# A change to a kernel

A Trainium2 kernel in Tile. Each change is traced through the code before it is run; then its result is given, and at the end why.

## The inputs

From the reference program:

~~~python
D_MODEL = 1024
BATCH = 1
SEQ = 1024
DEPTH = 1
SSM_WIDTH = D_MODEL // 2
SSM_GROUP = 16
SSM_GROUPS = SSM_WIDTH // SSM_GROUP
SSM_STATE = 64
DT_MIN = 1e-3
DT_MAX = 1e-1
CONV_CH = D_MODEL // 2
CONV_K = 3
HEAD_DIM = 64
N_HEADS = (D_MODEL // 2) // HEAD_DIM
N_KV_HEADS = 2
GQA = N_HEADS // N_KV_HEADS
ATTN_WIDTH = N_HEADS * HEAD_DIM
KV_WIDTH = N_KV_HEADS * HEAD_DIM
CMP_BLOCK = 32
SEL_BLOCK = 64
N_SELECT = 16
WINDOW = 512
CMP_HIDDEN = 256
Q_CHUNK = 64
FORCE_SCORE = 1e4
NSA_BRANCHES = 3
MIX_BRANCHES = 3
D_FF = -(-8 * D_MODEL // (3 * 256)) * 256
RMS_EPS = 1e-6
IN_WIDTH = SSM_WIDTH + 3 * CONV_CH + ATTN_WIDTH + 6 * KV_WIDTH + N_HEADS * NSA_BRANCHES + MIX_BRANCHES * D_MODEL
kernel_name = 'hybrid_s5_conv_nsa_gated_trunk'
_drawn_inputs = setup_inputs
def setup_inputs(seed: int = 0) -> dict:
    key = jax.random.key(seed)
    ks = jax.random.split(key, 24)
    f32 = jnp.float32
    nl, G, P, H = DEPTH, SSM_GROUPS, SSM_STATE, SSM_GROUP
    def nrm(k, shape, scale):
        return scale * jax.random.normal(k, shape, f32)
    return {
        'x': nrm(ks[0], (BATCH, SEQ, D_MODEL), 1.0),
        'mix_norm_g': 1.0 + nrm(ks[1], (nl, D_MODEL), 0.02),
        'w_in': nrm(ks[2], (nl, D_MODEL, IN_WIDTH), D_MODEL ** -0.5),
        'ssm_lam_re': -0.5 + nrm(ks[3], (nl, G, P), 0.01),
        'ssm_lam_im': jnp.pi * jnp.arange(P, dtype=f32) + nrm(ks[4], (nl, G, P), 0.01),
        'ssm_b_re': nrm(ks[5], (nl, G, P, H), (2 * H) ** -0.5),
        'ssm_b_im': nrm(ks[6], (nl, G, P, H), (2 * H) ** -0.5),
        'ssm_c_re': nrm(ks[7], (nl, G, H, P), 0.5 ** 0.5),
        'ssm_c_im': nrm(ks[8], (nl, G, H, P), 0.5 ** 0.5),
        'ssm_d': nrm(ks[9], (nl, SSM_WIDTH), 1.0),
        'ssm_log_dt': jax.random.uniform(ks[10], (nl, G), f32, float(np.log(DT_MIN)), float(np.log(DT_MAX))),
        'ssm_w_glu': nrm(ks[11], (nl, SSM_WIDTH, 2 * D_MODEL), SSM_WIDTH ** -0.5),
        'conv_w': nrm(ks[12], (nl, CONV_K, CONV_CH), CONV_K ** -0.5),
        'conv_w_out': nrm(ks[13], (nl, CONV_CH, D_MODEL), CONV_CH ** -0.5),
        'q_norm_g': 1.0 + nrm(ks[14], (nl, HEAD_DIM), 0.02),
        'k_norm_g': 1.0 + nrm(ks[15], (nl, NSA_BRANCHES, HEAD_DIM), 0.02),
        'cmp_pe': nrm(ks[16], (nl, 2, CMP_BLOCK, HEAD_DIM), 0.1),
        'cmp_w1': nrm(ks[17], (nl, 2, CMP_BLOCK * HEAD_DIM, CMP_HIDDEN), (CMP_BLOCK * HEAD_DIM) ** -0.5),
        'cmp_w2': nrm(ks[18], (nl, 2, CMP_HIDDEN, HEAD_DIM), CMP_HIDDEN ** -0.5),
        'nsa_w_o': nrm(ks[19], (nl, ATTN_WIDTH, D_MODEL), ATTN_WIDTH ** -0.5),
        'w_out': nrm(ks[20], (nl, D_MODEL, D_MODEL), D_MODEL ** -0.5),
        'ffn_norm_g': 1.0 + nrm(ks[21], (nl, D_MODEL), 0.02),
        'ffn_w_gate_up': nrm(ks[22], (nl, D_MODEL, 2 * D_FF), D_MODEL ** -0.5),
        'ffn_w_down': nrm(ks[23], (nl, D_FF, D_MODEL), D_FF ** -0.5),
    }
def setup_inputs(seed=0):
    import zlib
    import numpy as np
    out = dict(_drawn_inputs(seed))
    spreads = {}
    factors = {'mix_norm_g': 2.788,
     'ssm_lam_re': 200.0,
     'q_norm_g': 23.174,
     'k_norm_g': 23.972,
     'cmp_pe': 10.303,
     'ffn_norm_g': 11.93,
     'ssm_lam_im': 37.272,
     'ssm_b_re': 50.728,
     'ssm_b_im': 50.808,
     'ssm_c_re': 50.056,
     'ssm_c_im': 50.088,
     'ssm_log_dt': 38.408}
    for name, (base, spread) in spreads.items():
        noise = np.random.default_rng([zlib.crc32(name.encode()), seed]).standard_normal(out[name].shape)
        drawn = base * np.exp(spread * noise) if base else spread * noise
        out[name] = jnp.asarray(drawn.astype(out[name].dtype))
    for name, factor in factors.items():
        out[name] = (out[name] * factor).astype(out[name].dtype)
    return out
~~~

## The kernel

This version passes the check below. Parts that the changes do not touch are left out, as marked.

~~~python
from contextlib import ExitStack
import concourse.bass as bass
import concourse.tile as tile
from concourse import mybir
from concourse._compat import with_exitstack
from concourse.masks import make_identity
F32 = mybir.dt.float32
F32R = mybir.dt.float32r
I32 = mybir.dt.int32
AF = mybir.ActivationFunctionType
OP = mybir.AluOpType
AX = mybir.AxisListType
P = 128
S = 1024
D = 1024
NT = S // P
KD = D // P
HALF = 512
EPS = 1e-6
BIG = 1e30
C_U, C_B, C_C, C_X, C_Q = 0, 512, 1024, 1536, 2048
# ... lines 22 to 28 stand in the diff
        self.ctx, self.tc, self.nc = ctx, tc, tc.nc
        self.i, self.out, self.dbg = ins, out, dbg
        self.pool = ctx.enter_context(tc.tile_pool(name="pages", bufs=1))
        self.psum = ctx.enter_context(tc.tile_pool(name="psum", bufs=1, space=bass.MemoryType.PSUM))
        self.dram = ctx.enter_context(tc.tile_pool(name="spill", bufs=1, space=bass.MemoryType.DRAM))
    N_PAGES = 42
    N_HALF = 12
    def page(self, name, dt=F32):
        return self.pool.tile([P, 1024], dt, tag="pg", name=name, bufs=self.N_PAGES)
    def half(self, name, dt=F32):
        return self.pool.tile([P, 512], dt, tag="hp", name=name, bufs=self.N_HALF)
    def const(self, name, shape, dt=F32):
        return self.pool.tile(shape, dt, tag=name, name=name, bufs=1)
    def acc(self, name="acc"):
        return self.psum.tile([P, 512], F32, tag="acc", name=name, bufs=2)
    def wide(self, name="wide"):
        return self.psum.tile([P, 1024], F32, tag="wide", name=name, bufs=2)
    def pt(self, name="pt"):
        return self.psum.tile([P, 512], F32, tag="pt", name=name, bufs=1)
    def ob(self, name="ob"):
        return self.psum.tile([P, 512], F32, tag="ob", name=name, bufs=1)
    def split(self, hi, lo, src, lo_engine=None):
        self.nc.scalar.activation(hi, src, AF.Copy)
        (lo_engine or self.nc.vector).tensor_tensor(lo, src, hi.bitcast(F32), op=OP.subtract)
    def split_scaled(self, hi, lo, src, g):
        self.nc.scalar.activation(hi, src, AF.Identity, scale=g)
        self.nc.vector.scalar_tensor_tensor(lo, src, g, hi.bitcast(F32), op0=OP.mult, op1=OP.subtract)
    def stream(self, specs):
        self.specs, self.raw, self.parts = list(specs), {}, {}
        self.at = 0
        for n in range(self.AHEAD):
            self._fetch(n)
    AHEAD = 2
    LOOK = 1
    lo_pool = False
    def _fetch(self, n):
        if n >= len(self.specs) or n in self.raw:
            return
# ... lines 67 to 82 stand in the diff
            self._split(n + m)
        self.at += 1
        r = self.parts[n]
        self.parts[n] = None
        return r
    def cols(self, w, k0, nk, c0, nc_):
# ... lines 89 to 94 stand in the diff
        mh, ml = m
        n = len(ks)
        for j, k in enumerate(ks):
            self.nc.tensor.matmul(out, hi(k), mh(k), start=start and j == 0, stop=False)
            yield
            self.nc.tensor.matmul(out, hi(k), ml(k), start=False, stop=False)
            yield
            self.nc.tensor.matmul(out, lo(k), mh(k), start=False, stop=stop and j == n - 1)
            yield
    def run(self, g):
        for _ in g:
            pass
    def fill(self, n):
        if self.filler is None:
            return
        for _ in range(n):
            try:
                next(self.filler)
            except StopIteration:
# ... lines 114 to 135 stand in the diff
        ld = self.const("ld", [P, 2])
        nc.sync.dma_start(ld[R_DT:R_DT + 16, :], i["ssm_log_dt"][0].rearrange("(a g) -> a g", g=2))
# ... lines 138 to 144 stand in the diff
        self.qg = self.const("qg", [P, 1])
        nc.vector.tensor_scalar(self.qg, self.par[:, R_QG:R_QG + 1], 0.125, None, op0=OP.mult)
    def masks(self):
        nc = self.nc
        self.maskd = self.const("maskd", [P, P])
        self.maske = self.const("maske", [P, P])
# ... lines 151 to 153 left out
        nc.vector.tensor_scalar(self.maske, io[:, :P], 0.0, -BIG, op0=OP.is_le, op1=OP.mult)
        self.seen = self.const("seen", [P, NT, 32])
        self.hide = self.const("hide", [P, NT, 32])
        ic = io[:, 128:384].rearrange("p (t c) -> p t c", t=NT)
# ... lines 158 to 189 stand in the diff
            x = self.page("x")
            self.nc.sync.dma_start(x, self.i["x"][0, t * P:(t + 1) * P, :])
            r.append(x)
        return r
# ... lines 194 to 212 stand in the diff
            for k in range(KD):
                a, b = A[k // 4], B[k // 3]
                ca, cb = slice((k % 4) * 256, (k % 4) * 256 + 256), slice((k % 3) * 280, (k % 3) * 280 + 280)
                for e, (st, m) in enumerate(((self.hh, 0), (self.hh, 1), (self.hl, 0))):
                    f, l = k == 0 and e == 0, k == KD - 1 and e == 2
                    nc.tensor.matmul(ps[:, 0:256], st[k][:, tok], a[m][:, ca], start=f, stop=l)
                    nc.tensor.matmul(ps[:, 512:792], st[k][:, tok], b[m][:, cb], start=f, stop=l)
            v = ps.rearrange("p (b c) -> p b c", b=2)
            kr = self.kraw[t // 4][:, t % 4]
            nc.scalar.activation(kr.rearrange("p (b c) -> p b c", b=2), v[:, :, 0:128], AF.Copy)
            nc.vector.tensor_copy(self.G[:, t], ps[:, 768:792])
            for br in range(2):
                vv = v[:, br, 128:256].rearrange("p (g d) -> p g d", g=2)
                dst = self.V[br][t // 4][:, t % 4]
                nc.scalar.activation(dst[:, :, 0:64], vv, AF.Copy)
                nc.vector.tensor_tensor(dst[:, :, 64:128], vv, dst[:, :, 0:64].bitcast(F32), op=OP.subtract)
# ... lines 229 to 243 stand in the diff
    def k_stacks(self, h):
        nc = self.nc
        if h == 0:
            self.KS = [[(self.page("kh", F32R), self.page("kl", F32R)) for _ in range(2)] for _ in range(2)]
        t4 = slice(4 * h, 4 * h + 4)
        self.rstd(self.ssk[:, t4])
        kr = self.kraw[h].rearrange("p t (n d) -> p (t n) d", d=64)
        rs = self.ssk[:, t4].rearrange("p t n -> p (t n)")
        kd = []
        for half in range(2):
            o = self.page("kd").rearrange("p (n r d) -> p n r d", r=2, d=64)
            for r in range(2):
                nc.vector.tensor_tensor(o[:, :, r], kr[:, half * 8:half * 8 + 8],
                                        rs[:, half * 8:half * 8 + 8, None].to_broadcast([P, 8, 64]), op=OP.mult)
            kd.append(o)
        for br in range(2):
            for kv in range(2):
                ps = self.pt()
                for j in range(4):
                    n = j * 4 + br * 2 + kv
                    src = kd[n // 8][:, n % 8].rearrange("p r d -> p (r d)")
                    nc.tensor.transpose(ps[:, j * P:(j + 1) * P], src, self.ident)
                hi, lo = self.KS[br][kv]
                s = slice(h * HALF, h * HALF + HALF)
                self.split_scaled(hi[:, s], lo[:, s], ps, self.par[:, R_KG + 1 + br:R_KG + 2 + br])
                self.fill(8)
    def q_rows(self):
        nc = self.nc
        W = [self.weights() for _ in range(4)]
        self.q, self.ssq = [], self.const("ssq", [P, NT, 8])
        for t in range(NT):
            ps = self.acc()
            tok = slice(t * P, (t + 1) * P)
            yield from self.prod(ps, (lambda k: self.hh[k][:, tok], lambda k: self.hl[k][:, tok]),
                                 (lambda k: W[k // 2][0][:, (k % 2) * 512:(k % 2) * 512 + 512],
                                  lambda k: W[k // 2][1][:, (k % 2) * 512:(k % 2) * 512 + 512]), range(KD))
            q = self.half("q")
            nc.scalar.activation(q, ps, AF.Copy)
            sq = self.half("sq")
            nc.vector.tensor_tensor(sq, q, q, op=OP.mult)
            nc.vector.tensor_reduce(self.ssq[:, t], sq.rearrange("p (n d) -> p n d", d=64), axis=AX.X, op=OP.add)
            self.q.append(q)
    def block(self, w, m, ks, evac):
        wh = lambda k: w[0][:, k * P:(k + 1) * P]
        wl = lambda k: w[1][:, k * P:(k + 1) * P]
        for half in range(2):
            s = slice(half * HALF, half * HALF + HALF)
# ... lines 291 to 320 stand in the diff
                st = lambda x: (lambda j: x[:, (4 * q + j) * 64:(4 * q + j) * 64 + 64])
                mv = lambda x: (lambda j: x[:, j * 256:(j + 1) * 256])
                yield from self.prod(ps[:64, :256], (st(ah), st(al)), (mv(wh), mv(wl)), range(4),
                                     start=q == 0, stop=q == 3)
            o = self.half("h1")
            nc.scalar.activation(o[:64, :256], ps[:64, :256], AF.Gelu_apprx_tanh)
            h1.append(o)
# ... lines 328 to 330 left out
        w2h = self.const("w2h", [P, 2, 2, 64], F32R)
        w2l = self.const("w2l", [P, 2, 2, 64], F32R)
        self.split(w2h, w2l, w2)
        self.KC = self.const("kc", [P, 2, 2, 32], F32R)
        self.VC = self.const("VC", [32, 2, P], F32R)
        for which in range(2):
            ps = self.pt()
            for b in range(2):
                nc.tensor.transpose(ps[:, b * 64:(b + 1) * 64], h1[which][:64, b * P:(b + 1) * P], self.ident[:64, :64])
            hh, hl = self.half("h1h", F32R), self.half("h1l", F32R)
            self.split(hh[:, :128], hl[:, :128], ps[:, :128])
            yield
            ps = self.pt()
            for g in range(2):
                for _ in self.prod(ps[:32, g * 64:(g + 1) * 64],
                                   (lambda b: hh[:, b * 64 + g * 32:b * 64 + g * 32 + 32],
                                    lambda b: hl[:, b * 64 + g * 32:b * 64 + g * 32 + 32]),
                                   (lambda b: w2h[:, which, b], lambda b: w2l[:, which, b]), range(2)):
                    pass
            o = ps[:32, :128].rearrange("p (g d) -> p g d", g=2)
            if which:
# ... lines 352 to 354 left out
            kc, sq, ss = self.half("kc"), self.half("sq"), self.const("sskc", [32, 2])
# ... lines 356 to 359 left out
            nc.vector.tensor_reduce(ss, sv, axis=AX.X, op=OP.add)
            self.rstd(ss)
            kd = kc[:32, 128:384].rearrange("p (g r d) -> p g r d", g=2, r=2)
            for r in range(2):
                nc.vector.tensor_tensor(kd[:, :, r], kv, ss[:, :, None].to_broadcast([32, 2, 64]), op=OP.mult)
            yield
            ps = self.pt()
            for g in range(2):
                nc.tensor.transpose(ps[:, g * 32:(g + 1) * 32], kd[:, g].rearrange("p r d -> p (r d)"), self.ident[:32, :32])
            self.split_scaled(self.KC[:, :, 0], self.KC[:, :, 1], ps[:, :64].rearrange("p (g c) -> p g c", g=2),
                              self.par[:, R_KG:R_KG + 1])
    def gate_values(self):
        nc = self.nc
        g = self.G.rearrange("p t c -> p (t c)")
        nc.scalar.activation(g, g, AF.Tanh, scale=0.5)
        nc.vector.tensor_scalar(g, g, 0.5, 0.5, op0=OP.mult, op1=OP.add)
    def q_stack(self, t):
# ... lines 377 to 382 left out
        for r in range(2):
            nc.vector.tensor_tensor(qd[:, :, r], qv, self.ssq[:, t, :, None].to_broadcast([P, 8, 64]), op=OP.mult)
        self.QS[t] = self.page("qs", F32R).rearrange("p (n q) -> p n q", n=8)
        for g in range(2):
# ... lines 387 to 389 left out
            dst = self.QS[t][:, 4 * g:4 * g + 4].rearrange("p n q -> p (n q)")
# ... lines 391 to 396 left out
        ps = self.pt()
# ... lines 398 to 419 left out
        ps = self.pt()
# ... lines 421 to 429 left out
    def scores(self, t, kv, pair, br):
        nc = self.nc
        nb = t + 1 if br == 0 else min(t + 1, 5)
        k0 = (t + 1 - nb) * P
# ... lines 434 to 439 left out
        for hh in range(2):
# ... lines 441 to 463 left out
        for hh in range(2):
# ... lines 465 to 469 left out
    def chunk(self, unit, c):
# ... lines 471 to 473 left out
        ps = self.pt()
# ... lines 475 to 478 left out
        hi, lo = self.half("pth", F32R), self.half("ptl", F32R)
# ... lines 480 to 484 left out
    def flush(self):
# ... lines 486 to 488 left out
        ((t, kv, pair, br), ph, nb, b0), c, m, hi, lo = self.late
# ... lines 490 to 492 left out
        for j in range(m):
            b = b0 + c + j
            v = self.V[br][b // 4][:, b % 4, kv]
            nc.tensor.matmul(o, v, hi[:, j * 256:(j + 1) * 256], start=False, stop=False, skip_group_check=True)
            nc.tensor.matmul(o, v, lo[:, j * 256:(j + 1) * 256], start=False, stop=last and j == m - 1,
# ... lines 498 to 502 left out
    def pace(self, n):
        self.credit += n * self.FR
        self.fill(int(self.credit))
        self.credit -= int(self.credit)
    def o_out(self, t, kv, ob):
# ... lines 508 to 510 left out
        for r in range(2):
            pr = slice(r * 64, r * 64 + 64)
            hv = ob.rearrange("p (a r q) -> p a r q", a=2, r=2)[:, :, r]
            tv = tmp[pr, :256].rearrange("p (a q) -> p a q", a=2)
            nc.scalar.activation(tv, hv[64:128], AF.Copy)
            nc.vector.tensor_tensor(o[pr, :256].rearrange("p (a q) -> p a q", a=2), hv[0:64], tv, op=OP.add)
        for a in range(2):
            nc.sync.dma_start(self.spill_o[kv * 2 + a][:, t * P:(t + 1) * P], o[:, a * P:(a + 1) * P])
    def attention(self):
# ... lines 520 to 523 left out
        units = [(t, kv, pair, br) for t in range(NT) for kv in range(2) for pair in range(2) for br in range(2)]
        pc = self.cmp_scores(0)
        nxt = self.scores(*units[0])
        for n, u in enumerate(units):
            t, kv, pair, br = u
            for _ in nxt:
# ... lines 530 to 537 left out
            if (kv, pair, br) == (0, 0, 1) and t + 1 < NT:
                self.q_stack(t + 1)
            if (pair, br) == (0, 0):
# ... lines 541 to 543 left out
                self.o = self.ob()
# ... lines 545 to 552 left out
        self.flush()
    FR = 0.75
    def gates(self):
        nc = self.nc
        self.spill_g = [[self.dram.tile([P, 1024], F32, tag=f"sg{b}_{d}", name=f"sg{b}_{d}") for d in range(KD)]
                        for b in range(3)]
        for b in range(3):
            for d in range(KD):
                w = self.weights()
                def evac(half, s, ps):
                    o = self.half("tg")
                    nc.scalar.activation(o, ps, AF.Tanh, scale=0.5)
                    nc.sync.dma_start(self.spill_g[b][d][:, s], o)
                yield from self.block(w, (self.hh, self.hl), range(KD), evac)
    def u_rows(self):
        nc = self.nc
        W = [self.weights() for _ in range(4)]
        self.UN = [self.page("UN") for _ in range(4)]
        for j in range(8):
            ps = self.acc()
            tok = slice(j, None, 8)
            yield from self.prod(ps, (lambda k: self.hh[k][:, tok], lambda k: self.hl[k][:, tok]),
                                 (lambda k: W[k // 2][0][:, (k % 2) * 512:(k % 2) * 512 + 512],
                                  lambda k: W[k // 2][1][:, (k % 2) * 512:(k % 2) * 512 + 512]), range(KD))
            for q in range(4):
                o = self.UN[q].rearrange("p (g k h) -> p g k h", g=8, k=8)[:, :, 7 - j]
                v = ps[:, q * P:(q + 1) * P].rearrange("p (g h) -> p g h", g=8)
                if q % 2:
                    nc.vector.tensor_copy(o, v)
                else:
                    nc.scalar.activation(o, v, AF.Copy)
    def conv_rows(self):
        nc = self.nc
        self.cv = []
        for c in range(4):
# ... lines 588 to 591 left out
            def evac_x(half, s, ps):
# ... lines 593 to 595 left out
                w = [self.par[:, R_CW + k * 4 + c:R_CW + k * 4 + c + 1] for k in range(3)]
# ... lines 597 to 601 left out
            for evac in (evac_c, evac_x, evac_b):
                yield from self.block(self.weights(), (self.hh, self.hl), range(KD), evac)
            self.cv.append(cv)
# ... lines 605 to 619 left out
    def s5_setup(self):
# ... lines 621 to 623 left out
        lr, li, ldt = (self.par[:, r:r + N] for r in (R_LR, R_LI, R_DT))
        sc = self.half("s5s").rearrange("p (n a) -> p n a", a=N)
        (dt, la, ang, mag, k, r, x2, sn, cs, t0, t1, nr, den, fr, fi, wr, wi) = (sc[:, n] for n in range(17))
# ... lines 627 to 660 left out
        v.tensor_tensor(x2, r, r, op=OP.mult)
# ... lines 662 to 670 left out
        for _ in range(2):
# ... lines 672 to 719 left out
        for c, n in enumerate(("ssm_c_re", "ssm_c_im")):
# ... lines 721 to 726 left out
            for g in range(2):
                pr = slice(g * 64, g * 64 + 64)
# ... lines 729 to 731 left out
        ps = self.pt()
# ... lines 733 to 737 left out
    def s5_tables(self, q, fill=0):
        nc = self.nc
        v = nc.vector
        A = slice(4 * q, 4 * q + 4)
# ... lines 742 to 765 left out
        for c in range(2):
            nc.gpsimd.memset(cp[c], 0.0)
            for g in range(2):
                pr = slice(g * 64, g * 64 + 64)
# ... lines 770 to 785 left out
        ps = self.pt()
# ... lines 787 to 802 left out
    def s5_inputs(self, q, bp):
        nc = self.nc
        B = self.page("Bm").rearrange("p (a g c s) -> p a g c s", a=4, g=2, c=2)
        for half in range(2):
# ... lines 807 to 819 left out
        for half in range(2):
# ... lines 821 to 827 left out
    def s5_scan(self, q, U, B, ep):
        nc = self.nc
        v = nc.vector
        V = self.page("V5").rearrange("p (c a n) -> p c a n", c=2, a=4)
        for half in range(2):
# ... lines 833 to 875 left out
        for half in range(2):
# ... lines 877 to 891 left out
        for half in range(2):
# ... lines 893 to 899 left out
    def s5(self):
# ... lines 901 to 903 left out
        for q in range(4):
# ... lines 905 to 907 left out
            B = self.s5_inputs(q, bp)
# ... lines 909 to 914 left out
    def parts4(self, src):
        r = []
        for x in src:
            hi, lo = self.page("mhi", F32R), self.page("mlo", F32R)
            self.split(hi, lo, x)
            r.append((hi, lo))
# ... lines 921 to 925 left out
    def mix_plain(self, branch, src, first):
        nc = self.nc
        m = self.parts4(src)
        if first:
            self.m = [self.page("m") for _ in range(KD)]
        gn = self.gate_page(branch, 0)
        for d in range(KD):
            if d % 2 == 0:
                w = self.weights()
            g = gn
            if d + 1 < KD:
                gn = self.gate_page(branch, d + 1)
            wd = lambda x: (lambda k: x[:, k * 256 + (d % 2) * P:k * 256 + (d % 2) * P + P])
            for half in range(2):
                s = slice(half * HALF, half * HALF + HALF)
                ps = self.acc()
                yield from self.prod(ps, (wd(w[0]), wd(w[1])),
# ... lines 943 to 947 left out
    def mix_ssm(self):
        nc = self.nc
        m = self.parts4(self.yT)
        self.mh = [[(self.page("mxh", F32R), self.page("mxl", F32R)) for _ in range(4)] for _ in range(2)]
        gn = self.gate_page(0, 0)
        for d in range(KD):
            w = self.weights()
            g = gn
            if d + 1 < KD:
                gn = self.gate_page(0, d + 1)
            tg = self.page("tgp")
            for z in (1, 0):
                wd = lambda x: (lambda k: x[:, z * 512 + k * P:z * 512 + k * P + P])
                for half in range(2):
                    s = slice(half * HALF, half * HALF + HALF)
                    ps = self.acc()
                    yield from self.prod(ps, (wd(w[0]), wd(w[1])),
                                         (lambda k: m[0][k][:, s], lambda k: m[1][k][:, s]), range(4))
                    if z:
                        nc.scalar.activation(tg[:, s], ps, AF.Tanh, scale=0.5)
# ... lines 968 to 971 left out
            for half in range(2):
                hi, lo = self.mh[half][d // 2]
                o = slice((d % 2) * 512, (d % 2) * 512 + 512)
                self.split(hi[:, o], lo[:, o], tg[:, half * HALF:half * HALF + HALF])
    def out_rows(self):
        nc = self.nc
        self.x2 = []
        for t in range(NT):
# ... lines 980 to 986 stand in the diff
            for t in range(NT):
                ps = self.acc()
                col = lambda d: slice((d % 2) * 512 + (t % 4) * P, (d % 2) * 512 + (t % 4) * P + P)
                self.run(self.prod(ps, tuple((lambda d, z=z: self.mh[t // 4][d // 2][z][:, col(d)]) for z in range(2)),
                                   tuple((lambda d, z=z: W[d // 2][z][:, (d % 2) * 512:(d % 2) * 512 + 512])
                                         for z in range(2)), range(KD)))
# ... lines 993 to 1008 stand in the diff
        ah, al = self.page("ah", F32R), self.page("al", F32R)
        sg = [self.half("sg") for _ in range(2)]
        for z in range(2):
            w = self.weights()
            for half in range(2):
                h = self.h2[half]
                s = slice(half * HALF, half * HALF + HALF)
                ps = self.acc()
                self.run(self.prod(ps,
                                   (lambda k: w[0][:, k * P:(k + 1) * P], lambda k: w[1][:, k * P:(k + 1) * P]),
                                   tuple((lambda k, y=y: h[y][k // 2][:, (k % 2) * 512:(k % 2) * 512 + 512])
                                         for y in range(2)), range(KD)))
                if z == 0:
                    nc.scalar.activation(sg[half], ps, AF.Silu)
                else:
                    nc.vector.tensor_tensor(sg[half], sg[half], ps, op=OP.mult)
                    self.split(ah[:, s], al[:, s], sg[half])
        return ah, al
    def ffn_down(self, acts, last):
        nc = self.nc
        W = [self.weights() for _ in acts]
        for t in range(NT):
            tok = slice(t * P, (t + 1) * P)
            ps = self.wide()
            for c in range(2):
                cs = slice(c * 512, c * 512 + 512)
                self.run(self.prod(ps[:, cs], (lambda n: acts[n][0][:, tok], lambda n: acts[n][1][:, tok]),
                                   (lambda n: W[n][0][:, cs], lambda n: W[n][1][:, cs]), range(len(acts))))
            nc.vector.tensor_tensor(self.x2[t], self.x2[t], ps, op=OP.add)
            if last:
                nc.sync.dma_start(self.out[0, t * P:(t + 1) * P, :], self.x2[t])
    def ffn(self):
        self.LOOK = 2
        prev = None
        for c in range(0, NF, 2):
            a = [self.ffn_up(c)]
            if prev is not None:
                self.ffn_down(prev, False)
            a.append(self.ffn_up(c + 1))
            prev = a
        self.ffn_down(prev, True)
    def weight_list(self):
# ... lines 1051 to 1059 stand in the diff
        for c in range(4):
            L += [self.cols(w, 0, KD, c0 + c * P, P) for c0 in (C_C, C_X, C_B)]
        for m in (i["conv_w_out"][0], i["nsa_w_o"][0]):
            L += [self.cols(m, 0, 4, d * 256, 256) for d in range(4)]
        gl = i["ssm_w_glu"][0]
        def glu(d):
            def f(t):
# ... lines 1067 to 1072 stand in the diff
            L += [self.cols(i["w_out"][0], 2 * a, 2, c * 512, 512) for a in range(4)]
        gu, dn = i["ffn_w_gate_up"][0], i["ffn_w_down"][0]
        up = lambda f: [self.cols(gu, 0, KD, z * D_FF + f * P, P) for z in range(2)]
        down = lambda f: [self.cols(dn, f + n, 1, 0, 1024) for n in range(2)]
        for f in range(0, NF, 2):
            L += up(f)
            if f:
                L += down(f - 2)
            L += up(f + 1)
        L += down(NF - 2)
        return L
@with_exitstack
def trunk_kernel(ctx, tc, ins, out, dbg=None, upto=99):
    k = Trunk(ctx, tc, ins, out, dbg)
# ... lines 1087 to 1116 stand in the diff
            nc.sync.dma_start(dbg["hl"][j], k.hl[j].bitcast(F32))
        for br in range(2):
            for kv in range(2):
                for z in range(2):
                    nc.sync.dma_start(dbg["ks"][br, kv, z], k.KS[br][kv][z].bitcast(F32))
                nc.sync.dma_start(dbg["v"][br, kv], k.V[br][kv].rearrange("p t g d -> p (t g d)").bitcast(F32))
        nc.sync.dma_start(dbg["g"], k.G.rearrange("p t c -> p (t c)"))
        for t in range(8):
            nc.sync.dma_start(dbg["q"][t], k.q[t])
        for z in range(2):
            nc.sync.dma_start(dbg["kc"][z], k.KC[z].rearrange("p g c -> p (g c)").bitcast(F32))
        nc.sync.dma_start(dbg["vc"], k.VC.rearrange("p g c -> p (g c)").bitcast(F32))
        return
    k.filler = k.gates()
# ... lines 1131 to 1138 stand in the diff
        for b in range(3):
# ... lines 1140 to 1150 stand in the diff
            return
        yield from k.mix_plain(1, k.cv, True)
        o = []
        for a in range(4):
            t = k.page("oraw")
            nc.sync.dma_start(t, k.spill_o[a])
            o.append(t)
        yield from k.mix_plain(2, o, False)
# ... lines 1159 to 1166 stand in the diff
            nc.sync.dma_start(dbg["y"][a], k.yT[a])
        return
    k.run(k.mix_ssm())
    if upto == 4:
# ... lines 1171 to 1176 left out
    if upto == 5:
        for t in range(8):
            nc.sync.dma_start(dbg["x2"][t], k.x2[t])
        return
    k.ffn()
_INS = ['x', 'mix_norm_g', 'w_in', 'ssm_lam_re', 'ssm_lam_im', 'ssm_b_re', 'ssm_b_im', 'ssm_c_re', 'ssm_c_im',
        'ssm_d', 'ssm_log_dt', 'ssm_w_glu', 'conv_w', 'conv_w_out', 'q_norm_g', 'k_norm_g', 'cmp_pe', 'cmp_w1',
        'cmp_w2', 'nsa_w_o', 'w_out', 'ffn_norm_g', 'ffn_w_gate_up', 'ffn_w_down']
def kernel(**inputs):
    import numpy as np
    import concourse.bacc as bacc
    from concourse.bass_utils import run_bass_kernel_spmd
    nc = bacc.Bacc("TRN2", target_bir_lowering=False, num_devices=1)
    arrays, args = {}, {}
    for name in _INS:
        a = np.ascontiguousarray(inputs[name])
        arrays[f"in_{name}_dram"] = a
        args[name] = nc.dram_tensor(f"in_{name}_dram", a.shape, mybir.dt.from_np(a.dtype), kind="ExternalInput").ap()
    out = nc.dram_tensor("out_0_dram", (1, S, D), F32, kind="ExternalOutput").ap()
# ... lines 1196 to 1199 left out
~~~

## The check

Each version is built for the chip and then run in the instruction-level simulator with its race detector on. The run must end, and the outputs must be finite and agree with the reference within bounds. A version can fail by a data race, a semaphore race, a deadlock, NaN or inf, wrong values, a read of memory that it has not written, or a refusal by the build. The simulator fills memory that was never written with NaN and refuses most reads of bytes that still belong to an earlier tile. Tile gives a tile its slot at its first write; tiles of one tag take their slots in the order in which the code first writes them, while other ready work may be reordered; a deadlock over slots is found when the kernel is built.

## Change 1, to the kernel above

~~~diff
--- before.py
+++ after.py
@@ -22,7 +22,7 @@
 C_KC, C_VC, C_KS, C_VS, C_KW, C_VW, C_NG, C_MG = 2560, 2688, 2816, 2944, 3072, 3200, 3328, 3352
 D_FF = 2816
 NF = D_FF // P
-R_MG, R_FG, R_CW, R_LR, R_PE, R_LI, R_QG, R_KG, R_DT = 0, 8, 16, 28, 44, 76, 92, 93, 96
+R_CW, R_LR, R_PE, R_LI, R_QG, R_KG, R_DT = 16, 28, 44, 76, 92, 93, 96
 N_ROWS = 112
 class Trunk:
     def __init__(self, ctx, tc, ins, out, dbg):
@@ -67,16 +67,18 @@
         t = self.page("raw")
         for dst, src in self.specs[n](t):
             self.nc.sync.dma_start(dst, src)
-        self.raw[n] = t
+        self.raw[n] = t[:, :self.specs[n].used]
     def _split(self, n):
         if n >= len(self.specs) or n in self.parts:
             return
         self._fetch(n)
         hi, lo = self.page("whi", F32R), self.page("wlo", F32R)
-        self.split(hi, lo, self.raw[n], self.nc.gpsimd if self.lo_pool else None)
+        u = self.specs[n].used
+        self.split(hi[:, :u], lo[:, :u], self.raw[n], self.nc.gpsimd if self.lo_pool else None)
         self.raw[n] = None
         self.parts[n] = (hi, lo)
-        self._fetch(n + self.AHEAD)
+        for m in range(n + 1, n + self.AHEAD + 1):
+            self._fetch(m)
     def weights(self):
         n = self.at
         for m in range(self.LOOK + 1):
@@ -89,6 +91,7 @@
         def f(t):
             return [(t[:, :nk * nc_].rearrange("p (k c) -> p k c", k=nk),
                      w[k0 * P:(k0 + nk) * P, c0:c0 + nc_].rearrange("(k p) c -> p k c", p=P))]
+        f.used = nk * nc_
         return f
     def prod(self, out, w, m, ks, start=True, stop=True):
         hi, lo = w
@@ -114,22 +117,32 @@
                 self.filler = None
                 return
     filler = None
+    def drain(self):
+        if self.filler is not None:
+            self.run(self.filler)
+            self.filler = None
     def constants(self):
         nc, i = self.nc, self.i
         self.ident = self.const("ident", [P, P])
         make_identity(nc, self.ident)
         self.eps = self.const("eps", [P, 1])
         nc.vector.memset(self.eps, EPS)
+        g = self.half("gn")[:16, :P]
+        nc.scalar.dma_start(g[0:8], i["mix_norm_g"][0].rearrange("(r c) -> r c", c=P))
+        nc.scalar.dma_start(g[8:16], i["ffn_norm_g"][0].rearrange("(r c) -> r c", c=P))
+        ps = self.pt()
+        nc.tensor.transpose(ps[:, :16], g, self.ident[:16, :16])
+        self.gn = self.const("gn2", [P, 16])
+        nc.vector.tensor_copy(self.gn, ps[:, :16])
+    def parameters(self):
+        nc, i = self.nc, self.i
         pn = self.half("pn")[:, :P]
         nc.vector.memset(pn, 0.0)
         row = lambda r, n: pn[r:r + n, :]
-        nc.sync.dma_start(row(R_MG, 8), i["mix_norm_g"][0].rearrange("(r c) -> r c", c=P))
-        nc.sync.dma_start(row(R_QG, 1)[:, :64], i["q_norm_g"])
-        nc.sync.dma_start(row(R_QG, 1)[:, 64:], i["q_norm_g"])
-        nc.sync.dma_start(row(R_KG, 3)[:, :64], i["k_norm_g"][0])
-        nc.sync.dma_start(row(R_KG, 3)[:, 64:], i["k_norm_g"][0])
+        two = lambda r, n: row(r, n).rearrange("p (r d) -> p r d", r=2)
         nc.sync.dma_start(row(R_PE, 32), i["cmp_pe"][0].rearrange("w (j r) d -> (w j) (r d)", r=2))
-        nc.sync.dma_start(row(R_FG, 8), i["ffn_norm_g"][0].rearrange("(r c) -> r c", c=P))
+        nc.sync.dma_start(two(R_QG, 1), i["q_norm_g"][:, None, :].to_broadcast([1, 2, 64]))
+        nc.sync.dma_start(two(R_KG, 3), i["k_norm_g"][0][:, None, :].to_broadcast([3, 2, 64]))
         nc.sync.dma_start(row(R_CW, 12), i["conv_w"][0].rearrange("k (b c) -> (k b) c", c=P))
         nc.sync.dma_start(row(R_LR, 16), i["ssm_lam_re"][0].rearrange("(a g) p -> a (g p)", g=2))
         nc.sync.dma_start(row(R_LI, 16), i["ssm_lam_im"][0].rearrange("(a g) p -> a (g p)", g=2))
@@ -138,7 +151,7 @@
         for g in range(2):
             nc.vector.tensor_copy(pn[R_DT:R_DT + 16, g * 64:(g + 1) * 64],
                                   ld[R_DT:R_DT + 16, g:g + 1].to_broadcast([16, 64]))
-        ps = self.acc()
+        ps = self.pt()
         nc.tensor.transpose(ps[:, :N_ROWS], pn[:N_ROWS, :], self.ident[:N_ROWS, :N_ROWS])
         self.par = self.const("par", [P, N_ROWS])
         nc.vector.tensor_copy(self.par, ps[:, :N_ROWS])
@@ -158,32 +171,23 @@
         nc.gpsimd.iota(ic, pattern=[[-P, NT], [32, 32]], base=31, channel_multiplier=-1)
         nc.vector.tensor_scalar(self.seen, ic, 0.0, None, op0=OP.is_le)
         nc.vector.tensor_scalar(self.hide, ic, 0.0, -BIG, op0=OP.is_gt, op1=OP.mult)
-    def norm_rows(self, xs, ss, cols):
-        nc = self.nc
-        rs = ss[:, cols]
-        nc.scalar.activation(rs, rs, AF.Sqrt, bias=self.eps, scale=1.0 / D)
-        nc.vector.reciprocal(rs, rs)
-        outs = []
-        for j, x in enumerate(xs):
-            xn = self.page("xn")
-            nc.vector.tensor_scalar(xn, x, ss[:, cols][:, j:j + 1], None, op0=OP.mult)
-            outs.append(xn)
-        return outs
+    def norm_row(self, x, ss):
+        nc = self.nc
+        nc.scalar.activation(ss, ss, AF.Sqrt, bias=self.eps, scale=1.0 / D)
+        nc.vector.reciprocal(ss, ss)
+        xn = self.page("xn")
+        nc.vector.tensor_scalar(xn, x, ss, None, op0=OP.mult)
+        return xn
     def square_sum(self, x, ss_col):
         self.nc.scalar.activation(self.page("junk"), x, AF.Square, accum_out=ss_col)
     def transpose_rows(self, xs, dst, half, gcol):
         nc = self.nc
         for k in range(KD):
-            if k % 2 == 0:
-                ps = self.wide()
-            b = ps[:, (k % 2) * 512:(k % 2) * 512 + 512]
+            b = (self.acc, self.acc, self.pt, self.ob)[k % 4]()
             for j in range(4):
                 nc.tensor.transpose(b[:, j * P:(j + 1) * P], xs[j][:, k * P:(k + 1) * P], self.ident)
-            if k % 2:
-                for kk in (k - 1, k):
-                    b = ps[:, (kk % 2) * 512:(kk % 2) * 512 + 512]
-                    hi, lo = dst(kk)
-                    self.split_scaled(hi, lo, b, self.par[:, gcol + kk:gcol + kk + 1])
+            hi, lo = dst(k)
+            self.split_scaled(hi, lo, b, self.gn[:, gcol + k:gcol + k + 1])
     def load_x(self, half):
         r = []
         for t in range(half * 4, half * 4 + 4):
@@ -194,19 +198,17 @@
     def h_dst(self, half):
         s = slice(half * HALF, half * HALF + HALF)
         return lambda k: (self.hh[k][:, s], self.hl[k][:, s])
-    def kv_weights(self):
-        w = self.i["w_in"][0]
-        self.wA = [self.parts_of(self.cols(w, 4 * a, 4, C_KS, 256)) for a in range(2)]
-        self.wB = [self.parts_of(self.cols(w, 3 * b, min(3, KD - 3 * b), C_KW, 280)) for b in range(3)]
     def kv_rows(self, ts):
         nc = self.nc
-        A, B = self.wA, self.wB
         if 0 in ts:
+            self.wA = [self.weights() for _ in range(2)]
+            self.wB = [self.weights() for _ in range(3)]
             self.V = [[self.page("V", F32R).rearrange("p (t g d) -> p t g d", t=4, g=2) for _ in range(2)]
                       for _ in range(2)]
             self.kraw = [self.page("kraw").rearrange("p (t c) -> p t c", t=4) for _ in range(2)]
             self.G = self.const("G", [P, NT, 24])
             self.ssk = self.const("ssk", [P, NT, 4])
+        A, B = self.wA, self.wB
         for t in ts:
             ps = self.wide()
             tok = slice(t * P, (t + 1) * P)
@@ -229,15 +231,6 @@
             sq = self.half("sq")
             nc.vector.tensor_tensor(sq[:, :256], kr, kr, op=OP.mult)
             nc.vector.tensor_reduce(self.ssk[:, t], sq[:, :256].rearrange("p (n d) -> p n d", d=64), axis=AX.X, op=OP.add)
-    def parts_of(self, spec):
-        raw = self.page("raw")
-        used = 0
-        for dst, src in spec(raw):
-            self.nc.sync.dma_start(dst, src)
-            used = dst.shape[1] * dst.shape[2]
-        hi, lo = self.page("whi", F32R), self.page("wlo", F32R)
-        self.split(hi[:, :used], lo[:, :used], raw[:, :used])
-        return hi, lo
     def rstd(self, ss):
         self.nc.scalar.activation(ss, ss, AF.Sqrt, bias=self.eps[:ss.shape[0]], scale=1.0 / 64)
         self.nc.vector.reciprocal(ss, ss)
@@ -291,30 +284,34 @@
             ps = self.acc()
             yield from self.prod(ps, (wh, wl), (lambda k: m[0][k][:, s], lambda k: m[1][k][:, s]), ks)
             evac(half, s, ps)
-    def cmp_rows(self):
-        nc = self.nc
-        self.cA = []
+    def cmp_rows(self, half):
+        nc = self.nc
+        if half == 0:
+            self.wC = [self.weights() for _ in range(2)]
+            self.cA = [[self.page("cA"), self.page("cAh", F32R), self.page("cAl", F32R)] for _ in range(2)]
+        s = slice(half * HALF, half * HALF + HALF)
         for which in range(2):
-            w = self.weights()
-            A = self.page("cA")
-            Av = A.rearrange("p (j g c) -> p j g c", j=16, g=2)
-            def evac(half, s, ps):
-                for g in range(2):
-                    src = ps[g * 64:(g + 1) * 64].rearrange("p (c j r) -> p r j c", j=16, r=2)
-                    for r in range(2):
-                        pr = slice(r * 64, r * 64 + 64)
-                        pe = self.par[pr, R_PE + 16 * which:R_PE + 16 * which + 16]
-                        nc.vector.tensor_tensor(Av[pr, :, g, half * 16:half * 16 + 16], src[:, r],
-                                                pe[:, :, None].to_broadcast([64, 16, 16]), op=OP.add)
-            yield from self.block(w, (self.hh, self.hl), range(KD), evac)
-            hi, lo = self.page("cAh", F32R), self.page("cAl", F32R)
-            self.split(hi, lo, A)
-            self.cA.append((hi, lo))
+            A, hi, lo = self.cA[which]
+            cut = lambda x: x.rearrange("p (j g c) -> p j g c", j=16, g=2)
+            Av = cut(A)
+            wh, wl = self.wC[which]
+            ps = self.acc()
+            yield from self.prod(ps, (lambda k: wh[:, k * P:(k + 1) * P], lambda k: wl[:, k * P:(k + 1) * P]),
+                                 (lambda k: self.hh[k][:, s], lambda k: self.hl[k][:, s]), range(KD))
+            for g in range(2):
+                src = ps[g * 64:(g + 1) * 64].rearrange("p (c j r) -> p r j c", j=16, r=2)
+                for r in range(2):
+                    pr = slice(r * 64, r * 64 + 64)
+                    pe = self.par[pr, R_PE + 16 * which:R_PE + 16 * which + 16]
+                    nc.vector.tensor_tensor(Av[pr, :, g, half * 16:half * 16 + 16], src[:, r],
+                                            pe[:, :, None].to_broadcast([64, 16, 16]), op=OP.add)
+            if half:
+                self.split(hi, lo, A)
     def compress(self):
         nc = self.nc
         h1 = []
         for which in range(2):
-            ah, al = self.cA[which]
+            _, ah, al = self.cA[which]
             ps = self.pt()
             for q in range(4):
                 wh, wl = self.weights()
@@ -980,7 +977,7 @@
             x = self.page("x2")
             nc.sync.dma_start(x, self.i["x"][0, t * P:(t + 1) * P, :])
             self.x2.append(x)
-        ss = self.const("ss2", [P, NT])
+        ss, xn = self.const("ss2", [P, NT]), []
         for c in range(2):
             W = [self.weights() for _ in range(4)]
             cs = slice(c * 512, c * 512 + 512)
@@ -993,16 +990,14 @@
                 nc.vector.scalar_tensor_tensor(self.x2[t][:, cs], ps, 0.5, self.x2[t][:, cs], op0=OP.mult, op1=OP.add)
                 if c:
                     self.square_sum(self.x2[t], ss[:, t:t + 1])
-                    if t == 3:
-                        xn = self.norm_rows(self.x2[:4], ss, slice(0, 4))
+                    xn.append(self.norm_row(self.x2[t], ss[:, t:t + 1]))
                     if t == 4:
                         self.hh = [self.page("hh", F32R) for _ in range(4)]
                         self.hl = [self.page("hl", F32R) for _ in range(4)]
-                        self.transpose_rows(xn, lambda k: tuple(x[k // 2][:, (k % 2) * 512:(k % 2) * 512 + 512]
-                                                                for x in (self.hh, self.hl)), 0, R_FG)
-        xn = self.norm_rows(self.x2[4:], ss, slice(4, 8))
+                        self.transpose_rows(xn[:4], lambda k: tuple(x[k // 2][:, (k % 2) * 512:(k % 2) * 512 + 512]
+                                                                for x in (self.hh, self.hl)), 0, 8)
         h2 = [self.page("hh", F32R) for _ in range(4)], [self.page("hl", F32R) for _ in range(4)]
-        self.transpose_rows(xn, lambda k: tuple(x[k // 2][:, (k % 2) * 512:(k % 2) * 512 + 512] for x in h2), 1, R_FG)
+        self.transpose_rows(xn[4:], lambda k: tuple(x[k // 2][:, (k % 2) * 512:(k % 2) * 512 + 512] for x in h2), 1, 8)
         self.h2 = ((self.hh, self.hl), h2)
     def ffn_up(self, f):
         nc = self.nc
@@ -1051,9 +1046,11 @@
         i = self.i
         w = i["w_in"][0]
         L = [self.cols(w, 0, KD, C_KC, P), self.cols(w, 0, KD, C_VC, P)]
+        L += [self.cols(w, 4 * a, 4, C_KS, 256) for a in range(2)]
+        L += [self.cols(w, 3 * b, min(3, KD - 3 * b), C_KW, 280) for b in range(3)]
+        L += [self.cols(w, 2 * a, 2, C_Q, 512) for a in range(4)]
         for which in range(2):
             L += [self.cols(i["cmp_w1"][0, which], 4 * a, 4, 0, 256) for a in range(4)]
-        L += [self.cols(w, 2 * a, 2, C_Q, 512) for a in range(4)]
         for b in range(3):
             L += [self.cols(w, 0, KD, C_MG + b * D + d * P, P) for d in range(KD)]
         L += [self.cols(w, 2 * a, 2, C_U, 512) for a in range(4)]
@@ -1067,6 +1064,7 @@
                 v = t.rearrange("p (z k c) -> p z k c", z=2, k=4)
                 return [(v[:, z], gl[:, z * D + d * P:z * D + d * P + P].rearrange("(k p) c -> p k c", p=P))
                         for z in range(2)]
+            f.used = 1024
             return f
         L += [glu(d) for d in range(KD)]
         for c in range(2):
@@ -1087,30 +1085,39 @@
     nc = k.nc
     x0 = k.load_x(0)
     k.constants()
-    k.kv_weights()
+    k.AHEAD = 7
+    k.stream(k.weight_list())
+    k.parameters()
     x1 = k.load_x(1)
+    k.AHEAD = 2
     ss = k.const("ssx", [P, NT])
     k.hh = [k.page("hh", F32R) for _ in range(KD)]
     k.hl = [k.page("hl", F32R) for _ in range(KD)]
-    for j, x in enumerate(x0):
-        k.square_sum(x, ss[:, j:j + 1])
-    xn = k.norm_rows(x0, ss, slice(0, 4))
-    k.transpose_rows(xn, k.h_dst(0), 0, R_MG)
-    for j, x in enumerate(x1):
-        k.square_sum(x, ss[:, 4 + j:5 + j])
-    xn = k.norm_rows(x1, ss, slice(4, 8))
+    def norm(xs, c):
+        r = []
+        for j, x in enumerate(xs):
+            k.square_sum(x, ss[:, c + j:c + j + 1])
+            r.append(k.norm_row(x, ss[:, c + j:c + j + 1]))
+        return r
+    k.transpose_rows(norm(x0, 0), k.h_dst(0), 0, 0)
+    k.run(k.cmp_rows(0))
+    xn = norm(x1, 4)
     k.masks()
     k.kv_rows(range(0, 4))
-    k.transpose_rows(xn, k.h_dst(1), 1, R_MG)
+    k.transpose_rows(xn, k.h_dst(1), 1, 0)
     k.kv_rows(range(4, 8))
-    k.stream(k.weight_list())
-    k.filler = k.cmp_rows()
+    k.filler = k.cmp_rows(1)
     k.fill(12)
     k.k_stacks(0)
     k.k_stacks(1)
-    k.run(k.filler)
-    k.run(k.compress())
-    k.run(k.q_rows())
+    k.drain()
+    k.filler = k.q_rows()
+    k.fill(24)
+    for _ in k.compress():
+        k.fill(1)
+    for _ in k.s5_setup():
+        k.fill(8)
+    k.drain()
     if upto == 1:
         for j in range(8):
             nc.sync.dma_start(dbg["hh"][j], k.hh[j].bitcast(F32))
@@ -1131,8 +1138,7 @@
     k.lo_pool = True
     k.attention()
     k.lo_pool = False
-    if k.filler:
-        k.run(k.filler)
+    k.drain()
     if upto == 2:
         for a in range(4):
             nc.sync.dma_start(dbg["o"][a], k.spill_o[a])
@@ -1140,11 +1146,7 @@
             for d in range(8):
                 nc.sync.dma_start(dbg["tg"][b, d], k.spill_g[b][d])
         return
-    su = k.s5_setup()
-    k.filler = k.u_rows()
-    for _ in su:
-        k.fill(40)
-    k.run(k.filler)
+    k.run(k.u_rows())
     def tail():
         yield from k.conv_rows()
         if upto == 3:
@@ -1159,8 +1161,7 @@
     k.filler = tail()
     k.fill(24)
     k.s5()
-    if k.filler:
-        k.run(k.filler)
+    k.drain()
     if upto == 3:
         for a in range(4):
             nc.sync.dma_start(dbg["cv"][a], k.cv[a])
~~~

### Trace

1. The diff, in order.
 - `R_MG`, `R_FG` go. Rows 0 to 15 of `pn` stay zero, and the norm gains move to `gn2` [P,16].
 - `_fetch`/`_split` cut raw, hi and lo to `used` columns. `_split(n)` now fetches n+1 to n+AHEAD (tag `pg`, 42 slots).
 - `cols` and `glu` set `f.used`. `drain` is new.
 - `constants`/`parameters`: `gn` (tag `hp`), `pt` banks, broadcast DMAs into rows 92 to 95.
 - `norm_row` works row by row. `transpose_rows` uses `acc`, `acc`, `pt`, `ob` in place of `wide`.
 - `kv_rows` takes stream weights. `parts_of` is removed.
 - `cmp_rows(half)` is split into two calls, with `cA` as triples (`pg`).
 - `out_rows` normalises per row.
 - `weight_list` order: 0–1 KC/VC, 2–3 KS, 4–6 KW, 7–10 Q, 11–18 `cmp_w1`, then the rest.
 - Main: `AHEAD` is 7, then 2; `q_rows` becomes the filler under `compress` and `s5_setup`; `u_rows` runs alone.

2. Gains. `gn` rows 0–7 and 8–15 are both DMA-written before the [16,128] transpose. `gn2` gets all 16 columns, and the callers pass `gcol` 0 and 8 with k up to 7, so columns 0–15 are covered. `self.eps` is set before `norm_row`. These reads close.

3. Parameters. `two(R_KG, 3)` is [3,2,64], matching the source broadcast [3,2,64]; a repeated DMA source is allowed by the Trainium skill's DMA page, which forbids repeats only in the destination. The memset of `pn` precedes the row DMAs, and Tile orders overlapping writes. Row 95 stays 0 from that memset. Closed.

4. `used`. Specs with nk·nc = 1024 fill the page. KW gives 3·280 = 840, 840 and 2·280 = 560. `kv_rows` reads with `cb` at most (k%3)·280+280, so 840, and for k = 7 at most 560. No unwritten byte is read.

5. PSUM. `acc` 2 + `wide` 2×2 + `pt` 1 + `ob` 1 = 8 banks, unchanged. Transposes write 512 fp32 per bank, four groups of 128 columns with nothing accumulating between them. Closed.

6. `cmp_rows`. Half 0 writes `Av[..., 0:16]`, half 1 writes 16:32, and `split` runs only when `half` is 1. All of `A` is written by then. `compress` unpacks `_, ah, al`, matching the triple.

7. Page slots up to `cmp_rows(0)`. x0 4, raw 0–6 7, x1 4 = 15. xn replaces x0, with one transient junk page. The first transposes write hh and hl: 15 + 16 = 31, then xn leaves: 27. In `cmp_rows(0)`, two `weights()` calls with LOOK 1 split 0, 1, 2: six pages in, three raws out = 30. Two `A` pages make 32.

8. First `kv_rows`. xn of x1 replaces x1: 32. Five `weights()` calls split 3 to 7 (+10, raws 3–7 out −5) and fetch 7, 8, 9 (+3): 40. Then `kraw[0]`, `V[0][0]`, `V[1][0]` need 43. Is that a deadlock? The four xn pages leave through `transpose_rows(xn, k.h_dst(1), 1, 0)`, later in the code. Those transposes use `acc`/`pt`/`ob`, tags that `kv_rows` does not hold, and write hh/hl pages that already have slots. They are ready work that may run first, so xn frees four slots and `V[1][0]` gets one. This suspicion closes.

9. Second `kv_rows`: 39 + 3 = 42, which fits. Then wA/wB (10) leave: 32 = hh/hl 16, wC 4, A 2, parts 7 2, raw 8–9 2, V 4, kraw 2.

10. `k_stacks` with `cmp_rows(1)` as filler. kd +2 with kraw[0] out, KS pairs +2 each, and cAh/cAl +2 with `A` and one wC pair out −3. The running counts are 34, 33, 35, 37, 39, 36, 38, 40, then 38 as kd leaves. The second call peaks at 41. Afterwards 36 remain: hh/hl 16, V 4, KS 8, cA hi/lo 4, parts 7 2, raw 8–9 2.

11. `k.filler = k.q_rows(); k.fill(24)` first makes `W = [self.weights() for _ in range(4)]`, n = 7 to 10.
 - n=7: split 8 (+2−1), fetch 10: 38.
 - n=8: split 9, fetch 11: 40.
 - n=9: split 10, fetch 12: 42. Live: 16+4+8+4 = 32, parts 7–10 8, raw 11–12 2.
 - n=10: split 11 needs `whi` and `wlo`, the 43rd and 44th slots. Raw 11 leaves only after both are written.

12. Can any slot be freed first, as in step 8? The holders are these.
 - hh/hl are read later by `gates`. V and KS are read by attention.
 - cA is read by `compress` together with weights 11 to 18, which come after the blocked page.
 - raw 11 and 12 wait for their own splits.
 - Parts 7–10 leave when `q_rows` finishes its last matmul at t = 7, which itself needs no `pg` slot. That is the only possible escape.

13. Following that escape. Each t has 24 matmul yields. `fill(24)` issues t=0. `compress` then calls `fill(1)` per yield; its first `which` has 4·12 = 48 yields, so 72 yields of `q_rows` are traced before `h1[0]`, that is t=0, 1, 2, with t=2 not yet evacuated. The `hp` first-write order is therefore q0, sq0, q1, sq1, `h1[0]`, then q2 or later.
 `h1[0]` is written from a `ps` that needs weights 11–14, all behind `whi` of split 11. Tiles of one tag are first written in code order, so q2 cannot take its half before `h1[0]`. `acc` has two slots: t=2 and t=3 fill them, and t=4 needs t=2 evacuated. `q_rows` stops there, and parts 7–10 stay live.

14. The cycle: `whi` 11 waits for a page of parts 7–10; those wait for `q_rows` t=7; that waits for q2's half slot; q2 follows `h1[0]`; `h1[0]` waits for weights 11. Before the change `q_rows` ran after `compress`, when cA was gone, so the four extra pages were not live. A larger free count would need one of the listed holders to have no later reader, and each has one.

15. The remaining places. `norm_row` in `out_rows` holds xn per row, and `u_rows` now runs without `s5_setup` beside it. Neither is reached before the slot cycle.

16. Weighing. Values, PSUM use and operand legality raise nothing. The certain fault is the slot cycle of steps 11 to 14, independent of engine timing because it rests on the order of first writes and on a demand of 43 to 44 pages against 42. The forecast is a deadlock over slots, found while building.

Verdict before the run: it deadlocks (chance of passing: 10 in 100).

### Result

The version deadlocked.

~~~text
DeadlockException: Deadlock detected!
Tile whi_1047 (needed by I-1049, InstActivation from kernel.py::51) is waiting for a slot of tag 'pg' of pool 'pages' (bufs=42); all of that tag's slots are held by V_359, V_360, V_361, V_362, cAh_235, cAh_238, cAl_236, cAl_239, hh_126, hh_127, hh_128, hh_129, hh_130, hh_131, hh_132, hh_133, hl_134, hl_135, hl_136, hl_137, hl_138, hl_139, hl_140, hl_141, kh_900, kh_902, kh_904, kh_906, kl_901, kl_903, kl_905, kl_907, raw_1039, raw_1045, whi_1029, whi_1035, whi_1041, whi_353, wlo_1030, wlo_1036, wlo_1042, wlo_354.
Tile acc_1293 (needed by I-1294, InstMatmult from kernel.py::101) is waiting for a slot of tag 'acc' (without tag= or offset=, a tile's tag is its name) of pool 'psum' (bufs=2); all of that tag's slots are held by acc_1158, acc_1227.
If the tiles on a line above must be live at the same time, raise bufs= for their tag or give some of them another tag.
  line 1197, in kernel: with tile.TileContext(nc) as tc:
~~~

## Trying a fix

Steps 11 to 14 found this fault. `whi_1047` is the high half of split 11; its 42 `pg` holders are 16 `hh`/`hl`, 4 `V`, 8 `kh`/`kl`, 4 `cAh`/`cAl`, 8 pages of parts 7 to 10, and 2 `raw`. `acc_1293` waits behind `acc_1158` and `acc_1227`, as in step 13.

~~~diff
--- before.py
+++ after.py
@@ -1049,7 +1049,7 @@
         L += [self.cols(w, 4 * a, 4, C_KS, 256) for a in range(2)]
         L += [self.cols(w, 3 * b, min(3, KD - 3 * b), C_KW, 280) for b in range(3)]
-        L += [self.cols(w, 2 * a, 2, C_Q, 512) for a in range(4)]
         for which in range(2):
             L += [self.cols(i["cmp_w1"][0, which], 4 * a, 4, 0, 256) for a in range(4)]
+        L += [self.cols(w, 2 * a, 2, C_Q, 512) for a in range(4)]
         for b in range(3):
             L += [self.cols(w, 0, KD, C_MG + b * D + d * P, P) for d in range(KD)]
@@ -1112,8 +1112,7 @@
     k.k_stacks(1)
     k.drain()
+    k.run(k.compress())
     k.filler = k.q_rows()
     k.fill(24)
-    for _ in k.compress():
-        k.fill(1)
     for _ in k.s5_setup():
         k.fill(8)
~~~

`compress` now takes weights 7 to 14 before the query weights 15 to 18, so its pages peak at 40. The four `cAh`/`cAl` pages then leave, and `q_rows` peaks at 28 + 8 + 2 + 2 = 40 of 42. The new risk is `s5_setup`, still filled by `q_rows`: only two pages are spare until the query parts leave, and eight `q` halves of 12 stay live. Its left-out allocations likely fit, but that is not proved. Chance of passing: 62 in 100.

The patched version passed the check.

The build and the check passed, not run on a chip. The patch cures the fault: `cAh`/`cAl` leave before the four query pairs are needed. It gives up `q_rows` under `compress`, which now has no filler; the overlap with `s5_setup` stays. The "peak at 40" in `compress` assumes that spent pairs leave in time; a later split may wait for one. That `s5_setup` fits was guessed from left-out lines, and the run bears it out. No other place to mend shows.

## Why change 1 failed

The rule is that a wait for a slot is safe only if some holder of the tag can finish without anything behind the waiting first write. It comes from a slot being released only after all accessors of its tile, together with Tile's order of first writes within a tag. The earlier kernel was protected by `k.run(k.compress())` before `k.run(k.q_rows())`: `compress`, the last reader of `cA`, comes before `q_rows` and waits for nothing in it. The look-ahead may fetch and split the first query weights while `compress` still runs, but the `cA` pages can leave without `q_rows`, and the four query pairs then fit beside what is left.

On a chip. The build stops while the instructions are being ordered, so no program exists and nothing reaches a chip.

The trace in hindsight. The forecast was right, and steps 11 to 14 decided it. The message also settles step 8's doubt: all four V pages hold slots. The half-tag link of step 13 is not named in the message and stays likely.

False: step 3, "Row 95 stays 0 from that memset": `two(R_KG, 3)` covers rows 93, 94 and 95, so row 95 is written by the `k_norm_g` DMA.

Step 8 leaves out the `io` tile of `masks`, whose allocation is not printed. The patched version bears out step 14's remark on the old order: with `compress` run first, the build found no cycle.

To carry over. When a generator that holds several weights is turned into a filler beside code that uses the same prefetch stream, count the pages at its last look-ahead split, then check whether some holder can finish without anything that depends on the waiting first write, be it through data or through the order of first writes in this tag or another.
